# A change to a kernel

A Trainium2 kernel in Tile. Each change is traced through the code before it is run; then its result is given, and at the end why.

## The inputs

From the reference program:

~~~python
D_MODEL = 2048
BATCH = 1
SEQ = 1024
DEPTH = 1
PE_DIM = 256
MIX_WIDTH = D_MODEL
ML_WIDTH = MIX_WIDTH // 2
ML_HEADS = 4
ML_DV = ML_WIDTH // ML_HEADS
ML_DQK = ML_DV // 2
ML_QK = ML_HEADS * ML_DQK
ML_CONV = 4
ML_CHUNK = 64
HG_WIDTH = MIX_WIDTH - ML_WIDTH
HG_EXPAND = 128
HG_HEADS = HG_WIDTH // HG_EXPAND
HG_DV = HG_WIDTH // HG_HEADS
HG_FDIM = HG_HEADS * HG_EXPAND
HG_CHUNK = 64
EPS = 1e-6
SPLIT_SIZES = (ML_QK, ML_QK, ML_WIDTH, ML_WIDTH, ML_WIDTH, ML_HEADS, ML_HEADS,
               HG_FDIM, HG_FDIM, HG_WIDTH, HG_WIDTH)
IN_COLS = sum(SPLIT_SIZES)
kernel_name = "hymba_mlstm_hgrn2_block"
_drawn_inputs = setup_inputs
def setup_inputs(seed: int = 0) -> dict:
    key = jax.random.key(seed)
    ks = jax.random.split(key, 16)
    f32 = jnp.float32
    nrm = lambda k, shape, s: jax.random.normal(k, shape, f32) * s
    x = jax.random.normal(ks[0], (BATCH, SEQ, D_MODEL), f32)
    p = jax.random.normal(ks[1], (DEPTH, BATCH, SEQ, PE_DIM), f32)
    norm_w = 1.0 + nrm(ks[2], (DEPTH, D_MODEL), 0.05)
    w_in = nrm(ks[3], (DEPTH, D_MODEL, IN_COLS), D_MODEL ** -0.5)
    conv_w = nrm(ks[4], (DEPTH, ML_CONV, 2 * ML_QK), ML_CONV ** -0.5)
    conv_b = nrm(ks[5], (DEPTH, 2 * ML_QK), 0.02)
    ml_b_i = nrm(ks[6], (DEPTH, ML_HEADS), 0.1)
    ml_b_f = jnp.linspace(3.0, 6.0, ML_HEADS, dtype=f32)[None, :] + nrm(ks[7], (DEPTH, ML_HEADS), 0.1)
    ml_norm_w = 1.0 + nrm(ks[8], (DEPTH, ML_WIDTH), 0.05)
    hg_lb = nrm(ks[9], (DEPTH + 1, HG_FDIM), 0.1)
    hg_norm_w = 1.0 + nrm(ks[10], (DEPTH, HG_WIDTH), 0.05)
    w_out = nrm(ks[11], (DEPTH, MIX_WIDTH, D_MODEL), MIX_WIDTH ** -0.5)
    pe_norm_w = 1.0 + nrm(ks[12], (DEPTH, D_MODEL), 0.05)
    w_pg = nrm(ks[13], (DEPTH, D_MODEL, D_MODEL), D_MODEL ** -0.5)
    w_pe = nrm(ks[14], (DEPTH, PE_DIM, D_MODEL), PE_DIM ** -0.5)
    final_norm_w = 1.0 + nrm(ks[15], (D_MODEL,), 0.05)
    return {"x": x, "p": p, "norm_w": norm_w, "w_in": w_in, "conv_w": conv_w,
            "conv_b": conv_b, "ml_b_i": ml_b_i, "ml_b_f": ml_b_f, "ml_norm_w": ml_norm_w,
            "hg_lb": hg_lb, "hg_norm_w": hg_norm_w, "w_out": w_out, "pe_norm_w": pe_norm_w,
            "w_pg": w_pg, "w_pe": w_pe, "final_norm_w": final_norm_w}
def setup_inputs(seed=0):
    import zlib
    import numpy as np
    out = dict(_drawn_inputs(seed))
    spreads = {}
    factors = {'conv_b': 8.0,
     'ml_b_i': 200.0,
     'ml_norm_w': 6.327,
     'hg_norm_w': 3.356,
     'pe_norm_w': 27.984}
    for name, (base, spread) in spreads.items():
        noise = np.random.default_rng([zlib.crc32(name.encode()), seed]).standard_normal(out[name].shape)
        drawn = base * np.exp(spread * noise) if base else spread * noise
        out[name] = __import__('jax').numpy.asarray(drawn.astype(out[name].dtype))
    for name, factor in factors.items():
        out[name] = (out[name] * factor).astype(out[name].dtype)
    return out
~~~

## The kernel

This version passes the check below. Parts that the changes do not touch are left out, as marked.

~~~python
from contextlib import ExitStack
import numpy as np
import concourse.bass as bass
import concourse.tile as tile
from concourse import mybir
from concourse._compat import with_exitstack
F32 = mybir.dt.float32
F32R = mybir.dt.float32r
BF16 = mybir.dt.bfloat16
U32 = mybir.dt.uint32
AF = mybir.ActivationFunctionType
ALU = mybir.AluOpType
AX = mybir.AxisListType
P = 128
S = 1024
D = 2048
KT = D // P
HT = 512
NC = HT // P
EPS = 1e-6
AHEAD = 3
WP = 1056
BIG = 1e30
LEVELS = (1, 2, 4, 8, 16, 32, 64)
V_NORM, V_PEN, V_MLN, V_HGN, V_LB, V_CW, V_CB, V_END = 0, 16, 32, 40, 48, 64, 96, 104
@with_exitstack
def hybrid_layer(ctx: ExitStack, tc, x, xT, pT, w_blk, w_v0, w_out, w_pg, w_pe, vec, gb, fnw,
                 ident_in, causal_in, lmask_in, out):
    nc = tc.nc
    PS = bass.MemoryType.PSUM
    const = ctx.enter_context(tc.tile_pool(name="const", bufs=1))
    upool = ctx.enter_context(tc.tile_pool(name="upool", bufs=17))
    stage = ctx.enter_context(tc.tile_pool(name="stage", bufs=3))
    wpool = ctx.enter_context(tc.tile_pool(name="wpool", bufs=3))
    small = ctx.enter_context(tc.tile_pool(name="small", bufs=3))
    pj = ctx.enter_context(tc.tile_pool(name="pj", bufs=4, space=PS))
    mx = ctx.enter_context(tc.tile_pool(name="mx", bufs=4, space=PS))
    mixctx = ExitStack()
    mix = mixctx.enter_context(tc.tile_pool(name="mix", bufs=1))
    def psj(name):
        return pj.tile([P, 512], F32, tag="pj", name=name)
    def psm(name):
        return mx.tile([P, 512], F32, tag="mx", name=name)
    vec_sb = const.tile([P, V_END], F32, name="vec_sb")
    nc.sync.dma_start(out=vec_sb, in_=vec)
    ident = const.tile([P, P], F32, name="ident")
    nc.sync.dma_start(out=ident, in_=ident_in)
    causal = const.tile([P, P], F32, name="causal")
    nc.sync.dma_start(out=causal, in_=causal_in)
    lmask = mix.tile([P, len(LEVELS), 64], U32, name="lmask")
    nc.sync.dma_start(out=lmask, in_=lmask_in)
    gb_sb = const.tile([4, 2], F32, name="gb_sb")
    nc.sync.dma_start(out=gb_sb, in_=gb)
    neghalf = const.tile([P, 8], F32, name="neghalf")
    nc.vector.memset(neghalf, -0.5)
    ones = const.tile([P, P], F32, name="ones")
    nc.vector.memset(ones, 1.0)
    lb = const.tile([P, 8], F32, name="lb")
    oml = const.tile([P, 8], F32, name="oml")
    l0 = vec_sb[:, V_LB:V_LB + 8]
    l1 = vec_sb[:, V_LB + 8:V_LB + 16]
    lt = const.tile([P, 4, 8], F32, name="lt")
    nc.vector.tensor_tensor(out=lt[:, 0], in0=l0, in1=l1, op=ALU.max)
    nc.vector.tensor_tensor(out=lt[:, 1], in0=l0, in1=lt[:, 0], op=ALU.subtract)
    nc.vector.tensor_tensor(out=lt[:, 2], in0=l1, in1=lt[:, 0], op=ALU.subtract)
    nc.scalar.activation(out=lt[:, 1:3], in_=lt[:, 1:3], func=AF.Exp)
    nc.vector.tensor_tensor(out=lt[:, 3], in0=lt[:, 1], in1=lt[:, 2], op=ALU.add)
    nc.vector.reciprocal(out=lt[:, 3], in_=lt[:, 3])
    nc.vector.tensor_tensor(out=lb, in0=lt[:, 1], in1=lt[:, 3], op=ALU.mult)
    nc.vector.tensor_scalar(out=oml, in0=lb, scalar1=-1.0, scalar2=1.0, op0=ALU.mult, op1=ALU.add)
    mcar = const.tile([4, 1], F32, name="mcar")
    nc.vector.memset(mcar, 0.0)
    ctail = const.tile([P, 8, 3], F32, name="ctail")
    nc.vector.memset(ctail, 0.0)
    rst = mix.tile([4, HT], F32, name="rst")
    nc.vector.memset(rst, 1.0)
    nc.vector.memset(rst.rearrange("p (c t) -> p c t", t=P)[:, :, 0:1], 0.0)
    state_c = [None] * 4
    state_s = [None] * 8
    y_dram = [[tc.dram_tile([P, HT], F32, name=f"y_{h}_{k}") for k in range(KT)] for h in range(2)]
    h_dram = [tc.dram_tile([P, D], F32, name=f"h_{t}") for t in range(8)]
    def split(dst_hi, dst_lo, src):
        nc.scalar.copy(out=dst_hi, in_=src)
        nc.vector.tensor_tensor(out=dst_lo, in0=src, in1=dst_hi.bitcast(F32), op=ALU.subtract)
    def rstd_of(ss, n, width, name, tag="rstd"):
        r = small.tile([P, width], F32, tag=tag, name=name)
        nc.vector.tensor_scalar(out=r, in0=ss, scalar1=1.0 / n, scalar2=EPS, op0=ALU.mult, op1=ALU.add)
        nc.gpsimd.tensor_tensor(out=r, in0=r, in1=neghalf[:, 0:width], op=ALU.pow)
        return r
    w_order, w_tiles = [], []
    for half in range(2):
        for b in range(32):
            for pc in range(4):
                src = w_v0 if b == 0 else w_blk[b - 1]
                w_order.append((f"{half}_{b}_{pc}", src[:, pc * 4:(pc + 1) * 4, :]))
    for half in range(2):
        for cb in range(4):
            for pc in range(8):
                w_order.append((f"o{half}_{cb}_{pc}", w_out[cb, :, pc * 2:(pc + 1) * 2, :]))
        for cb in range(4):
            for pref in ("a", "b") if half == 1 and cb == 3 else ("",):
                w_order.append((f"{pref}e{half}_{cb}", w_pe[cb]))
                for pc in range(8):
                    w_order.append((f"{pref}g{half}_{cb}_{pc}", w_pg[cb, :, pc * 2:(pc + 1) * 2, :]))
    def next_piece():
        nm, src = w_order[len(w_tiles)]
        n = src.shape[1] * src.shape[2]
        raw = wpool.tile([P, WP], F32, tag="wraw", name=f"raw_{nm}")[:, 0:n]
        nc.sync.dma_start(out=raw, in_=src.rearrange("p k c -> p (k c)"))
        hl = wpool.tile([P, 2, WP], F32R, tag="whl", name=f"hl_{nm}")[:, :, 0:n]
        split(hl[:, 0], hl[:, 1], raw)
        w_tiles.append((nm, hl))
    def load_piece(name):
        while len(w_tiles) < len(w_order) and (len(w_tiles) < AHEAD or w_order[len(w_tiles) - AHEAD][0] != name):
            next_piece()
        return dict(w_tiles[-AHEAD - 4:])[name]
    def prep_stats(half):
        ss = small.tile([P, NC, 4], F32, tag="ssx", name=f"ssx{half}")
        nc.vector.memset(ss, 0.0)
        W = 1024 if half == 0 else 512
        for t in range(NC):
            for j in range(D // W):
                src = x[half * HT + t * P:half * HT + (t + 1) * P, j * W:(j + 1) * W]
                if half == 0:
                    xs = mix.tile([P, 2, HT], F32, tag="qk", bufs=4, name=f"xs{t}_{j}").rearrange("p a b -> p (a b)")
                else:
                    xs = stage.tile([P, 512], F32, tag="xs", name=f"xs{half}_{t}_{j}")
                nc.sync.dma_start(out=xs, in_=src)
                if half == 0 and j == 0:
                    nc.vector.tensor_tensor_reduce(out=xs, in0=xs, in1=xs, scale=1.0, scalar=0.0, op0=ALU.mult,
                                                   op1=ALU.add, accum_out=ss[:, t, j:j + 1])
                else:
                    nc.scalar.activation(out=xs, in_=xs, func=AF.Square, accum_out=ss[:, t, j:j + 1])
        s4 = small.tile([P, NC], F32, tag="s4", name=f"s4x{half}")
        nc.vector.tensor_reduce(out=s4, in_=ss, axis=AX.X, op=ALU.add)
        r = rstd_of(s4, D, NC, f"rx{half}", tag="rstdx")
        dg = mix.tile([P, NC, P], F32, tag="dg", bufs=1, name=f"dgx{half}")
        nc.vector.tensor_tensor(out=dg, in0=ident.unsqueeze(1).broadcast_to([P, NC, P]),
                                in1=r.unsqueeze(2).broadcast_to([P, NC, P]), op=ALU.mult)
        pb = psm(f"rb{half}")
        nc.tensor.matmul(pb, lhsT=ones, rhs=dg.rearrange("p c t -> p (c t)"), start=True, stop=True)
        rb = mix.tile([P, 512], F32, tag="rb", bufs=2, name=f"rbs{half}")
        nc.vector.tensor_copy(out=rb, in_=pb)
        return r, rb
    def prep_u(half):
        us = []
        for k in range(KT):
            if half == 0 and k % 4 == 0 and k // 4 < AHEAD:
                next_piece()
            xt = stage.tile([P, HT], F32, tag="xs", name=f"xt{half}_{k}")
            nc.sync.dma_start(out=xt, in_=xT[k * P:(k + 1) * P, half * HT:(half + 1) * HT])
            u = upool.tile([P, 2, HT], F32R, tag="u", name=f"u{half}_{k}")
            w = vec_sb[:, V_NORM + k:V_NORM + k + 1]
            nc.scalar.activation(out=u[:, 0], in_=xt, func=AF.Copy, scale=w)
            nc.vector.scalar_tensor_tensor(out=u[:, 1], in0=xt, scalar=w, in1=u[:, 0].bitcast(F32),
                                           op0=ALU.mult, op1=ALU.subtract)
            us.append(u)
        return us
    def mm3(ps, ah, al, bh, bl, first, last):
        nc.tensor.matmul(ps, lhsT=ah, rhs=bh, start=first, stop=False)
        nc.tensor.matmul(ps, lhsT=ah, rhs=bl, start=False, stop=False)
        nc.tensor.matmul(ps, lhsT=al, rhs=bh, start=False, stop=last)
    def proj_ch(half, us, b):
        ps = [psj(f"pj{half}_{b}_{i}") for i in range(2)]
        for pc in range(4):
            hl = load_piece(f"{half}_{b}_{pc}")
            for kk in range(4):
                k = pc * 4 + kk
                for i in range(2):
                    sl = slice(kk * 256 + i * P, kk * 256 + (i + 1) * P)
                    mm3(ps[i], hl[:, 0, sl], hl[:, 1, sl], us[k][:, 0], us[k][:, 1], k == 0, k == KT - 1)
        return ps
    def proj_tok(half, us, b, n=256):
        ps = [psj(f"pt{half}_{b}_{i}") for i in range(NC)]
        for pc in range(4):
            hl = load_piece(f"{half}_{b}_{pc}")
            for kk in range(4):
                k = pc * 4 + kk
                sl = slice(kk * n, (kk + 1) * n)
                for t in range(NC):
                    ts = slice(t * P, (t + 1) * P)
                    mm3(ps[t][:, 0:n], us[k][:, 0, ts], us[k][:, 1, ts], hl[:, 0, sl], hl[:, 1, sl],
                        k == 0, k == KT - 1)
        return ps
    def gates(half, pv, rc):
        gp = small.tile([P, NC, 8], F32, tag="gp", name=f"gp{half}")
        for t in range(NC):
            nc.vector.tensor_scalar(out=gp[:, t], in0=pv[t][:, 256:264], scalar1=rc[:, t:t + 1], scalar2=None,
                                    op0=ALU.mult)
        prow = [psm(f"prow{half}_{i}") for i in range(2)]
        for i in range(2):
            for t in range(NC):
                nc.tensor.transpose(prow[i][0:4, t * P:(t + 1) * P], gp[:, t, i * 4:(i + 1) * 4], ident)
        g = []
        for i, (tag, bufs) in enumerate((("gate", 2), ("gate", 2), ("rowb", 1), ("h", 1))):
            gt = mix.tile([P, 2, HT], F32, tag=tag, bufs=bufs, name=f"grows{half}_{i}")
            g += [gt[0:4, 0], gt[0:4, 1]]
        ip, fp, t1, t2, t3, b_, m_, be = g
        nc.scalar.activation(out=ip, in_=prow[0][0:4, :], func=AF.Identity, bias=gb_sb[:, 0:1])
        nc.scalar.activation(out=fp, in_=prow[1][0:4, :], func=AF.Identity, bias=gb_sb[:, 1:2])
        nc.vector.scalar_tensor_tensor(out=t1, in0=fp, scalar=-1.0, in1=fp, op0=ALU.mult, op1=ALU.max)
        nc.scalar.activation(out=t1, in_=t1, func=AF.Exp, scale=-1.0)
        nc.vector.tensor_scalar(out=t2, in0=t1, scalar1=2.0, scalar2=None, op0=ALU.add)
        nc.vector.reciprocal(out=t2, in_=t2)
        nc.vector.tensor_tensor(out=t1, in0=t1, in1=t2, op=ALU.mult)
        nc.vector.tensor_tensor(out=t2, in0=t1, in1=t1, op=ALU.mult)
        nc.vector.tensor_scalar(out=t3, in0=t2, scalar1=1.0 / 17, scalar2=None, op0=ALU.mult)
        for n in (15, 13, 11, 9, 7, 5, 3):
            nc.vector.scalar_tensor_tensor(out=t3, in0=t3, scalar=1.0 / n, in1=t2, op0=ALU.add, op1=ALU.mult)
# ... lines 210 to 214 left out
        mp = small.tile([4, NC], F32, tag="mp", name=f"mp{half}")
# ... lines 216 to 227 left out
        alast = small.tile([4, NC], F32, tag="alast", name=f"alast{half}")
        nc.vector.tensor_copy(out=alast, in_=al.rearrange("p (c t) -> p c t", t=P)[:, :, P - 1])
        nc.vector.tensor_tensor(out=aw.rearrange("p (c t) -> p c t", t=P), in0=be.rearrange("p (c t) -> p c t", t=P),
                                in1=alast.unsqueeze(2).broadcast_to([4, NC, P]), op=ALU.add)
        stk = mix.tile([P, HT], F32, tag="y", bufs=2, name=f"stk{half}")[0:68]
        nc.vector.memset(stk, 0.0)
        nc.vector.tensor_copy(out=stk[0:4, :], in_=be)
        nc.scalar.activation(out=stk[32:36, :], in_=m_, func=AF.Exp, scale=-1.0)
        nc.scalar.activation(out=stk[64:68, :], in_=aw, func=AF.Exp)
        pc = psm(f"gcol{half}")
        for c in range(NC):
            nc.tensor.transpose(pc[:, c * 68:(c + 1) * 68], stk[:, c * P:(c + 1) * P], ident[0:68, 0:68])
        cols = mix.tile([P, NC, 68], F32, tag="gcols", bufs=2, name=f"gcols{half}")
        nc.vector.tensor_copy(out=cols, in_=pc[:, 0:NC * 68].rearrange("p (c r) -> p c r", r=68))
        rows = tc.dram_tile([4, 2, HT], F32, name=f"rows{half}")
        nc.sync.dma_start(out=rows[:, 0, :], in_=al)
        nc.sync.dma_start(out=rows[:, 1, :], in_=wi)
        return cols, rows
    def mlstm_unit(half, us, hd, rs, gc):
        rc, rb = rs
        n = f"{half}_{hd}"
        b0 = hd * 4
        pv = proj_tok(half, us, b0, 264 if hd == 0 else 256)
        vt = mix.tile([P, NC, 257], F32, tag="vt", bufs=2, name=f"vt{n}")
        nc.vector.memset(vt[:, :, 256:257], 1.0)
        for t in range(NC):
            nc.scalar.activation(out=vt[:, t, 0:256], in_=pv[t][:, 0:256], func=AF.Copy, scale=rc[:, t:t + 1])
        if hd == 0:
            gc = gates(half, pv, rc)
        cols, rows = gc
        rowb = mix.tile([P, 2, HT], F32, tag="rowb", bufs=1, name=f"rowb{n}")
        nc.sync.dma_start(out=rowb, in_=rows[hd:hd + 1, :, :].broadcast_to([P, 2, HT]))
        ab, wb = rowb[:, 0], rowb[:, 1]
        pqk = proj_ch(half, us, b0 + 1)
        raw = mix.tile([P, 2, HT + 3], F32, tag="raw", bufs=1, name=f"raw{n}")
        qk = mix.tile([P, 2, HT], F32, tag="qk", bufs=4, name=f"qk{n}")
        sg = mix.tile([P, 2, HT], F32, tag="sg", bufs=1, name=f"sg{n}")
        for i in range(2):
            ci = i * 4 + hd
            rw, cv = raw[:, i], qk[:, i]
            nc.vector.tensor_copy(out=rw[:, 0:3], in_=ctail[:, ci])
            nc.vector.tensor_tensor(out=rw[:, 3:], in0=pqk[i], in1=rb, op=ALU.mult)
            if half == 0:
                nc.vector.tensor_copy(out=ctail[:, ci], in_=rw[:, HT:HT + 3])
            def w(tap):
                o = V_CW + ci * 4 + tap
                return vec_sb[:, o:o + 1]
            cb = vec_sb[:, V_CB + ci:V_CB + ci + 1]
            nc.vector.tensor_scalar(out=cv, in0=rw[:, 0:HT], scalar1=w(0), scalar2=None, op0=ALU.mult)
            for tap in (1, 2, 3):
                nc.vector.scalar_tensor_tensor(out=cv, in0=rw[:, tap:tap + HT], scalar=w(tap), in1=cv,
                                               op0=ALU.mult, op1=ALU.add)
            nc.scalar.activation(out=sg[:, i], in_=cv, func=AF.Sigmoid, bias=cb)
            nc.vector.scalar_tensor_tensor(out=cv, in0=cv, scalar=cb, in1=sg[:, i], op0=ALU.add, op1=ALU.mult)
        q, k = qk[:, 0], qk[:, 1]
        nc.vector.tensor_scalar(out=k, in0=k, scalar1=float(P ** -0.5), scalar2=None, op0=ALU.mult)
        gate = mix.tile([P, 2, HT], F32, tag="gate", bufs=2, name=f"gate{n}")
        po = proj_ch(half, us, b0 + 2)
        for i in range(2):
            nc.vector.tensor_tensor(out=gate[:, i], in0=po[i], in1=rb, op=ALU.mult)
        nc.scalar.activation(out=gate, in_=gate, func=AF.Sigmoid)
        pz = proj_ch(half, us, b0 + 3)
        zz = mix.tile([P, 2, HT], F32, tag="tot", bufs=1, name=f"zz{n}")
        sz = mix.tile([P, 2, HT], F32, tag="sg", bufs=1, name=f"sz{n}")
        for i in range(2):
            nc.vector.tensor_tensor(out=zz[:, i], in0=pz[i], in1=rb, op=ALU.mult)
        nc.scalar.activation(out=sz, in_=zz, func=AF.Sigmoid)
        nc.vector.tensor_tensor(out=zz, in0=zz, in1=sz, op=ALU.mult)
        nc.vector.tensor_tensor(out=gate, in0=gate, in1=zz, op=ALU.mult)
        dq = mix.tile([P, 2 * NC, P], F32, tag="at", bufs=1, name=f"dq{n}")
        dm = dq[:, 0:NC]
        qh = dq[:, NC:].rearrange("p c t -> p (c t)")
        nc.vector.tensor_tensor(out=dm, in0=ab.rearrange("p (c t) -> p c t", t=P),
                                in1=causal.unsqueeze(1).broadcast_to([P, NC, P]), op=ALU.add)
        for c in range(NC):
            nc.scalar.activation(out=dm[:, c], in_=dm[:, c], func=AF.Exp, bias=cols[:, c, hd:hd + 1])
# ... lines 304 to 312 left out
        kh = mix.tile([P, 2 * NC, P], F32, tag="kh", bufs=1, name=f"kh{n}")[:, 0:NC]
        nc.vector.tensor_tensor(out=kh, in0=pkt.rearrange("p (c t) -> p c t", t=P),
                                in1=cols[:, :, 64 + hd:65 + hd].broadcast_to([P, NC, P]), op=ALU.mult)
        nc.vector.tensor_tensor(out=qh, in0=q, in1=wb, op=ALU.mult)
        h = mix.tile([P, 2, HT], F32, tag="h", bufs=1, name=f"h{n}").rearrange("p a b -> p (a b)").rearrange("p (c v) -> p c v", v=256)
        ss = small.tile([P, NC], F32, tag="s4", name=f"ssh{n}")
        for c in range(NC):
            ts = slice(c * P, (c + 1) * P)
            C = state_c[hd]
            pn = psm(f"pn{n}_{c}")
            nc.tensor.matmul(pn[:, 0:257], lhsT=dm[:, c], rhs=vt[:, c], start=True, stop=C is None)
            if C is not None:
                nc.tensor.matmul(pn[:, 0:257], lhsT=qh[:, ts], rhs=C, start=False, stop=True)
            if not (half == 1 and c == NC - 1):
                pu = psm(f"pu{n}_{c}")
                nc.tensor.matmul(pu[:, 0:257], lhsT=kh[:, c], rhs=vt[:, c], start=True, stop=True)
                Cn = mix.tile([P, 257], F32, tag=f"C{hd}", bufs=2, name=f"C{n}_{c}")
                if C is None:
                    nc.vector.tensor_copy(out=Cn, in_=pu[:, 0:257])
                else:
                    nc.vector.scalar_tensor_tensor(out=Cn, in0=C, scalar=wb[:, c * P + P - 1:c * P + P],
                                                   in1=pu[:, 0:257], op0=ALU.mult, op1=ALU.add)
                state_c[hd] = Cn
            r = small.tile([P, 1], F32, tag="r", name=f"r{n}_{c}")
            nc.scalar.activation(out=r, in_=pn[:, 256:257], func=AF.Abs)
            nc.vector.tensor_tensor(out=r, in0=r, in1=cols[:, c, 32 + hd:33 + hd], op=ALU.max)
            nc.vector.reciprocal(out=r, in_=r)
            nc.vector.tensor_scalar(out=h[:, c], in0=pn[:, 0:256], scalar1=r, scalar2=None, op0=ALU.mult)
            jk = mix.tile([P, 512], BF16, tag="junk", bufs=1, name=f"jkh{n}_{c}")
            nc.scalar.activation(out=jk[:, 0:256], in_=h[:, c], func=AF.Square, accum_out=ss[:, c:c + 1])
        r4 = rstd_of(ss, 256, NC, f"rh{n}")
        dg = mix.tile([P, NC, P], F32, tag="dg", bufs=1, name=f"dgh{n}")
        nc.vector.tensor_tensor(out=dg, in0=ident.unsqueeze(1).broadcast_to([P, NC, P]),
                                in1=r4.unsqueeze(2).broadcast_to([P, NC, P]), op=ALU.mult)
        for i in range(2):
            pt = psm(f"pth{n}_{i}")
            for c in range(NC):
                nc.tensor.matmul(pt[:, c * P:(c + 1) * P], lhsT=h[:, c, i * P:(i + 1) * P], rhs=dg[:, c],
                                 start=True, stop=True)
            kt = hd * 2 + i
            y = mix.tile([P, HT], F32, tag="y", bufs=2, name=f"y{n}_{i}")
            nc.vector.scalar_tensor_tensor(out=y, in0=pt, scalar=vec_sb[:, V_MLN + kt:V_MLN + kt + 1],
                                           in1=gate[:, i], op0=ALU.mult, op1=ALU.mult)
            nc.gpsimd.dma_start(out=y_dram[half][kt], in_=y)
        return gc
    def hgrn_unit(half, us, pr, rs):
        rc, rb = rs
        b0 = 16 + pr * 4
        n = f"{half}_{pr}"
        H2 = 2 * NC
        pv = proj_tok(half, us, b0)
        vt = mix.tile([P, NC, 257], F32, tag="vt", bufs=2, name=f"hv{n}")
        for t in range(NC):
            nc.scalar.activation(out=vt[:, t, 0:256], in_=pv[t][:, 0:256], func=AF.Copy, scale=rc[:, t:t + 1])
        def v_of(i, c):
            return vt[:, c, i * P:(i + 1) * P]
        q = mix.tile([P, 2, HT], F32, tag="qk", bufs=4, name=f"hq{n}")
        kG = mix.tile([P, 2, HT], F32, tag="qk", bufs=4, name=f"kg{n}")
        f = mix.tile([P, 2, HT + 3], F32, tag="raw", bufs=1, name=f"f{n}")
        f = f.rearrange("p a b -> p (a b)")[:, 0:2 * HT].rearrange("p (a b) -> p a b", b=HT)
        gate = mix.tile([P, 2, HT], F32, tag="gate", bufs=2, name=f"hgate{n}")
        for i in range(2):
# ... lines 375 to 377 left out
            sg = mix.tile([P, 2, HT], F32, tag="sg", bufs=1, name=f"hs{n}_{i}")
# ... lines 379 to 386 left out
        sg = mix.tile([P, 2, HT], F32, tag="sg", bufs=1, name=f"hsg{n}")
# ... lines 388 to 393 left out
        at = mix.tile([P, H2, P], F32, tag="at", bufs=1, name=f"at{n}")
# ... lines 395 to 402 left out
        T = f.rearrange("p a b -> p (a b)")
        tot = mix.tile([P, 2, HT], F32, tag="tot", bufs=1, name=f"tot{n}").rearrange("p a b -> p (a b)")
        toff = 0
        for li, s in enumerate(LEVELS):
            nb = P // (2 * s)
            M = 64 if s == 64 else P
# ... lines 409 to 429 left out
            T = Tn
            toff += nblk
        kh = mix.tile([P, H2, P], F32, tag="kh", bufs=1, name=f"hkh{n}")
        prev = [[None] * NC, [None] * NC]
        for i in range(2):
# ... lines 435 to 444 left out
            for c in range(NC):
# ... lines 446 to 448 left out
                Sn = mix.tile([P, P], F32, tag=f"S{hd}", bufs=1, name=f"Sh{n}_{i}_{c}") if c == NC - 1 else \
                    mix.tile([P, P], F32, tag="Sw", bufs=6, name=f"Sw{n}_{i}_{c}")
# ... lines 451 to 456 left out
        ss = small.tile([P, H2], F32, tag="ss8", name=f"hss{n}")
        pos = []
        for i in range(2):
# ... lines 460 to 469 left out
            for c in range(NC):
                jk = mix.tile([P, 512], BF16, tag="junk", bufs=1, name=f"hjk{n}_{i}_{c}")
# ... lines 472 to 474 left out
        hn = mix.tile([P, H2, P], F32, tag="h", bufs=1, name=f"hn{n}")
        for i in range(2):
            hd = pr * 2 + i
            nc.vector.tensor_tensor(out=hn[:, i * NC:(i + 1) * NC], in0=pos[i].rearrange("p (c t) -> p c t", t=P),
                                    in1=r8[:, i * NC:(i + 1) * NC].unsqueeze(2).broadcast_to([P, NC, P]), op=ALU.mult)
            pt = psm(f"hpt{n}_{i}")
            for c in range(NC):
                nc.tensor.transpose(pt[:, c * P:(c + 1) * P], hn[:, i * NC + c], ident)
            y = mix.tile([P, HT], F32, tag="y", bufs=2, name=f"hy{n}_{i}")
            nc.vector.scalar_tensor_tensor(out=y, in0=pt, scalar=vec_sb[:, V_HGN + hd:V_HGN + hd + 1],
                                           in1=gate[:, i], op0=ALU.mult, op1=ALU.mult)
            nc.gpsimd.dma_start(out=y_dram[half][8 + hd], in_=y)
    rs = None
    for half in range(2):
        us = prep_u(half)
        if rs is None:
            rs = prep_stats(0)
        gc = None
        for hd in range(4):
            gc = mlstm_unit(half, us, hd, rs, gc)
        nrs = prep_stats(1) if half == 0 else None
        for pr in range(4):
            hgrn_unit(half, us, pr, rs)
        rs = nrs
    mixctx.close()
    tl = ctx.enter_context(tc.tile_pool(name="tl", bufs=1, reuse_waits="tile"))
    for half in range(2):
        ys = []
        for k in range(KT):
            yr = stage.tile([P, HT], F32, tag="xs", name=f"yr{half}_{k}")
            nc.sync.dma_start(out=yr, in_=y_dram[half][k])
            y = upool.tile([P, 2, HT], F32R, tag="u", name=f"ys{half}_{k}")
            split(y[:, 0], y[:, 1], yr)
            ys.append(y)
        pp = tl.tile([P, 2, 2 * HT], F32R, tag="pp", bufs=1, name=f"pp{half}")
        for kk in range(2):
            pr_ = stage.tile([P, HT], F32, tag="xs", name=f"praw{half}_{kk}")
# ... lines 512 to 514 left out
        ss = small.tile([P, NC, 4], F32, tag="ssx", name=f"ss2_{half}")
        for cb in range(4):
            ps = [psj(f"po{half}_{cb}_{t}") for t in range(NC)]
            for pc in range(8):
                hl = load_piece(f"o{half}_{cb}_{pc}")
                for kk in range(2):
                    k = pc * 2 + kk
                    for t in range(NC):
                        ts = slice(t * P, (t + 1) * P)
                        sl = slice(kk * 512, (kk + 1) * 512)
                        mm3(ps[t], ys[k][:, 0, ts], ys[k][:, 1, ts], hl[:, 0, sl], hl[:, 1, sl], k == 0, k == KT - 1)
            hts = []
            for t in range(NC):
                tt = half * NC + t
                cs = slice(cb * 512, (cb + 1) * 512)
                xr = tl.tile([P, 512], F32, tag="xr", bufs=4, name=f"xr{half}_{cb}_{t}")
                nc.sync.dma_start(out=xr, in_=x[tt * P:(tt + 1) * P, cs])
                ht = tl.tile([P, 512], F32, tag="ht", bufs=4, name=f"ht{half}_{cb}_{t}")
                nc.vector.tensor_tensor(out=ht, in0=ps[t], in1=xr, op=ALU.add)
                jk = tl.tile([P, 512], BF16, tag="junk2", bufs=1, name=f"jk2{half}_{cb}_{t}")
                nc.scalar.activation(out=jk, in_=ht, func=AF.Square, accum_out=ss[:, t, cb:cb + 1])
                nc.gpsimd.dma_start(out=h_dram[tt][:, cs], in_=ht)
                hts.append(ht)
            for j in range(4):
                k = cb * 4 + j
                pt = psm(f"pht{half}_{k}")
                for t in range(NC):
                    nc.tensor.transpose(pt[:, t * P:(t + 1) * P], hts[t][:, j * P:(j + 1) * P], ident)
                hn = tl.tile([P, 2, HT], F32R, tag="hn2", bufs=16, name=f"hnt{half}_{k}")
                pw = vec_sb[:, V_PEN + k:V_PEN + k + 1]
                nc.scalar.activation(out=hn[:, 0], in_=pt, func=AF.Copy, scale=pw)
                nc.vector.scalar_tensor_tensor(out=hn[:, 1], in0=pt, scalar=pw, in1=hn[:, 0].bitcast(F32),
                                               op0=ALU.mult, op1=ALU.subtract)
                hns[k] = hn
        s4 = small.tile([P, NC], F32, tag="s4", name=f"s42_{half}")
        nc.vector.tensor_reduce(out=s4, in_=ss, axis=AX.X, op=ALU.add)
        r2 = rstd_of(s4, D, NC, f"r2_{half}")
        ss3 = small.tile([P, NC, 4], F32, tag="ssx", name=f"ss3_{half}")
        h2 = [[None] * 4 for t in range(NC)]
        def gate_block(cb, ts_, pref):
# ... lines 555 to 565 left out
            for pc in range(8):
                hl = load_piece(f"{pref}g{half}_{cb}_{pc}")
                for kk in range(2):
                    k = pc * 2 + kk
                    for t in ts_:
                        ts = slice(t * P, (t + 1) * P)
                        sl = slice(kk * 512, (kk + 1) * 512)
                        mm3(ps[t], hns[k][:, 0, ts], hns[k][:, 1, ts], hl[:, 0, sl], hl[:, 1, sl], k == 0, k == KT - 1)
            fb = tl.tile([P, 512], F32, tag="fb", bufs=1, name=f"fb{pref}{half}_{cb}")
            nc.sync.dma_start(out=fb, in_=fnw[:, cs].broadcast_to([P, 512]))
            for t in ts_:
                tt = half * NC + t
                hr = tl.tile([P, 512], F32, tag="xr", bufs=4, name=f"hr{half}_{cb}_{t}")
                nc.sync.dma_start(out=hr, in_=h_dram[tt][:, cs])
                gt = tl.tile([P, 512], F32, tag="ht", bufs=4, name=f"gt{half}_{cb}_{t}")
                nc.scalar.activation(out=gt, in_=ps[t], func=AF.Sigmoid, scale=r2[:, t:t + 1])
                nc.vector.tensor_tensor(out=gt, in0=pe_sb[t], in1=gt, op=ALU.mult)
                if h2[t][cb] is None:
                    h2t = upool.tile([P, 2, HT], F32, tag="u", name=f"h2_{half}_{cb}_{t}")
                    c0 = cb - cb % 2
                    h2[t][c0], h2[t][c0 + 1] = h2t[:, 0], h2t[:, 1]
                hh = h2[t][cb]
                nc.vector.tensor_tensor(out=hh, in0=gt, in1=hr, op=ALU.add)
                jk = tl.tile([P, 512], BF16, tag="junk2", bufs=1, name=f"jk3{half}_{cb}_{t}")
                nc.scalar.activation(out=jk, in_=hh, func=AF.Square, accum_out=ss3[:, t, cb:cb + 1])
                nc.vector.tensor_tensor(out=hh, in0=hh, in1=fb, op=ALU.mult)
                if cb == 3:
                    s1 = small.tile([P, 1], F32, tag="s1", name=f"s1_{half}_{t}")
                    nc.vector.tensor_reduce(out=s1, in_=ss3[:, t], axis=AX.X, op=ALU.add)
                    r3 = rstd_of(s1, D, 1, f"r3_{half}_{t}")
                    for c in range(4):
# ... lines 597 to 599 left out
                        else:
                            nc.scalar.activation(out=ho, in_=ho, func=AF.Copy, scale=r3)
                        nc.sync.dma_start(out=out[tt * P:(tt + 1) * P, c * 512:(c + 1) * 512], in_=ho)
        for cb in range(4):
            if half == 1 and cb == 3:
                gate_block(cb, (0, 1), "a")
                gate_block(cb, (2, 3), "b")
            else:
                gate_block(cb, range(NC), "")
def _layout(inp):
    f = np.float32
    x = np.ascontiguousarray(np.asarray(inp["x"])[0])
    w = np.asarray(inp["w_in"])[0]
    cols = []
    for h in range(4):
        cols.append([(1024 + h * 256, 256)])
        cols.append([(h * 128, 128), (512 + h * 128, 128)])
        cols.append([(2048 + h * 256, 256)])
        cols.append([(3072 + h * 256, 256)])
    for p in range(4):
        q, fg, i, g = 4104 + p * 256, 5128 + p * 256, 6152 + p * 256, 7176 + p * 256
        cols.append([(i, 256)])
        cols.append([(q, 128), (fg, 128)])
        cols.append([(q + 128, 128), (fg + 128, 128)])
        cols.append([(g, 256)])
    v0 = np.empty((P, KT, 264), f)
    v0[:, :, 0:256] = w[:, 1024:1280].reshape(KT, P, 256).transpose(1, 0, 2)
    v0[:, :, 256:264] = w[:, 4096:4104].reshape(KT, P, 8).transpose(1, 0, 2)
    blk = np.empty((31, P, KT, 256), f)
    for b, cs in enumerate(cols[1:]):
        o = 0
        for c, n in cs:
            blk[b, :, :, o:o + n] = w[:, c:c + n].reshape(KT, P, n).transpose(1, 0, 2)
            o += n
    def blocks(m, kt):
        return np.ascontiguousarray(np.asarray(m)[0].reshape(kt, P, 4, 512).transpose(2, 1, 0, 3))
    vec = np.empty((P, V_END), f)
    vec[:, V_NORM:V_NORM + 16] = np.asarray(inp["norm_w"])[0].reshape(16, P).T
    vec[:, V_PEN:V_PEN + 16] = np.asarray(inp["pe_norm_w"])[0].reshape(16, P).T
    vec[:, V_MLN:V_MLN + 8] = np.asarray(inp["ml_norm_w"])[0].reshape(8, P).T
    vec[:, V_HGN:V_HGN + 8] = np.asarray(inp["hg_norm_w"])[0].reshape(8, P).T
    vec[:, V_LB:V_LB + 16] = np.asarray(inp["hg_lb"]).reshape(16, P).T
    vec[:, V_CW:V_CW + 32] = np.asarray(inp["conv_w"])[0].reshape(4, 8, P).transpose(2, 1, 0).reshape(P, 32)
    vec[:, V_CB:V_CB + 8] = np.asarray(inp["conv_b"])[0].reshape(8, P).T
    gb = np.stack([np.asarray(inp["ml_b_i"])[0], np.asarray(inp["ml_b_f"])[0]], axis=1)
    ident = np.eye(P, dtype=f)
    jj, tt = np.meshgrid(np.arange(P), np.arange(P), indexing="ij")
    causal = np.where(jj <= tt, 0.0, -BIG).astype(f)
# ... lines 648 to 661 left out
def kernel(**inputs):
# ... lines 663 to 666 left out
    for name, a in _layout(inputs).items():
        arrays[f"in_{name}_dram"] = a
        args.append(nc.dram_tensor(f"in_{name}_dram", a.shape, mybir.dt.from_np(a.dtype), kind="ExternalInput").ap())
    args.append(nc.dram_tensor("out_0_dram", (S, D), F32, kind="ExternalOutput").ap())
# ... lines 671 to 675 left out
~~~

## The check

Each version is built for the chip and then run in the instruction-level simulator with its race detector on. The run must end, and the outputs must be finite and agree with the reference within bounds. A version can fail by a data race, a semaphore race, a deadlock, NaN or inf, wrong values, a read of memory that it has not written, or a refusal by the build. The simulator fills memory that was never written with NaN and refuses most reads of bytes that still belong to an earlier tile. Tile gives a tile its slot at its first write; tiles of one tag take their slots in the order in which the code first writes them, while other ready work may be reordered; a deadlock over slots is found when the kernel is built. The race detector takes semaphore waits and drains, with what follows from them, as order. Queue order serves between TensorE's matmuls and transposes, except in the row-tile case below; on another engine it does not order a compute instruction's write after an earlier compute instruction's read, whatever the distance. It also counts as data races, when nothing orders them, two engines on one PSUM bank and 32-partition quadrant, reads included; two matmuls from different row tiles of one tiling mode into one bank and quadrant; and two Pool instructions in which different Q7 cores both read or both write the same 16 partitions, the cores being counted from each operand's start partition. A wait on an engine's compute instruction covers its earlier compute instructions. Most reads of SBUF or PSUM bytes last written under another tensor's name are refused, padding included.

## Change 1, to the kernel above

~~~diff
--- before.py
+++ after.py
@@ -35,6 +35,8 @@
     small = ctx.enter_context(tc.tile_pool(name="small", bufs=3))
     pj = ctx.enter_context(tc.tile_pool(name="pj", bufs=4, space=PS))
     mx = ctx.enter_context(tc.tile_pool(name="mx", bufs=4, space=PS))
+    mlctx = ExitStack()
+    mlp = mlctx.enter_context(tc.tile_pool(name="mlp", bufs=1, side="right"))
     mixctx = ExitStack()
     mix = mixctx.enter_context(tc.tile_pool(name="mix", bufs=1))
     def psj(name):
@@ -44,13 +46,9 @@
     vec_sb = const.tile([P, V_END], F32, name="vec_sb")
     nc.sync.dma_start(out=vec_sb, in_=vec)
     ident = const.tile([P, P], F32, name="ident")
-    nc.sync.dma_start(out=ident, in_=ident_in)
     causal = const.tile([P, P], F32, name="causal")
-    nc.sync.dma_start(out=causal, in_=causal_in)
     lmask = mix.tile([P, len(LEVELS), 64], U32, name="lmask")
-    nc.sync.dma_start(out=lmask, in_=lmask_in)
     gb_sb = const.tile([4, 2], F32, name="gb_sb")
-    nc.sync.dma_start(out=gb_sb, in_=gb)
     neghalf = const.tile([P, 8], F32, name="neghalf")
     nc.vector.memset(neghalf, -0.5)
     ones = const.tile([P, P], F32, name="ones")
@@ -72,7 +70,7 @@
     nc.vector.memset(mcar, 0.0)
     ctail = const.tile([P, 8, 3], F32, name="ctail")
     nc.vector.memset(ctail, 0.0)
-    rst = mix.tile([4, HT], F32, name="rst")
+    rst = mlp.tile([4, HT], F32, name="rst")
     nc.vector.memset(rst, 1.0)
     nc.vector.memset(rst.rearrange("p (c t) -> p c t", t=P)[:, :, 0:1], 0.0)
     state_c = [None] * 4
@@ -91,7 +89,7 @@
     for half in range(2):
         for b in range(32):
             for pc in range(4):
-                src = w_v0 if b == 0 else w_blk[b - 1]
+                src = w_v0 if b == 2 else w_blk[b]
                 w_order.append((f"{half}_{b}_{pc}", src[:, pc * 4:(pc + 1) * 4, :]))
     for half in range(2):
         for cb in range(4):
@@ -144,11 +142,21 @@
         return r, rb
     def prep_u(half):
         us = []
+        spare = ("at", "kh", "tot", "sg", "h", "gate", "gate", "raw")
         for k in range(KT):
-            if half == 0 and k % 4 == 0 and k // 4 < AHEAD:
-                next_piece()
-            xt = stage.tile([P, HT], F32, tag="xs", name=f"xt{half}_{k}")
-            nc.sync.dma_start(out=xt, in_=xT[k * P:(k + 1) * P, half * HT:(half + 1) * HT])
+            if half == 0:
+                if k % 4 == 0 and k // 4 < AHEAD:
+                    next_piece()
+                if k % 2 == 0:
+                    tag = spare[k // 2]
+                    xt2 = mix.tile([P, 2, HT + 3] if tag == "raw" else [P, 2, HT], F32, tag=tag,
+                                   bufs=2 if tag == "gate" else 1, name=f"xt{half}_{k}")
+                    xt2 = xt2.rearrange("p a b -> p (a b)")[:, 0:2 * HT].rearrange("p (a b) -> p a b", b=HT)
+                    nc.sync.dma_start(out=xt2, in_=xT[k * P:(k + 2) * P, 0:HT].rearrange("(a p) t -> p a t", p=P))
+                xt = xt2[:, k % 2]
+            else:
+                xt = stage.tile([P, HT], F32, tag="xs", name=f"xt{half}_{k}")
+                nc.sync.dma_start(out=xt, in_=xT[k * P:(k + 1) * P, half * HT:(half + 1) * HT])
             u = upool.tile([P, 2, HT], F32R, tag="u", name=f"u{half}_{k}")
             w = vec_sb[:, V_NORM + k:V_NORM + k + 1]
             nc.scalar.activation(out=u[:, 0], in_=xt, func=AF.Copy, scale=w)
@@ -156,6 +164,11 @@
                                            op0=ALU.mult, op1=ALU.subtract)
             us.append(u)
         return us
+    def load_consts():
+        nc.sync.dma_start(out=ident, in_=ident_in)
+        nc.sync.dma_start(out=causal, in_=causal_in)
+        nc.sync.dma_start(out=lmask, in_=lmask_in)
+        nc.sync.dma_start(out=gb_sb, in_=gb)
     def mm3(ps, ah, al, bh, bl, first, last):
         nc.tensor.matmul(ps, lhsT=ah, rhs=bh, start=first, stop=False)
         nc.tensor.matmul(ps, lhsT=ah, rhs=bl, start=False, stop=False)
@@ -193,7 +206,7 @@
                 nc.tensor.transpose(prow[i][0:4, t * P:(t + 1) * P], gp[:, t, i * 4:(i + 1) * 4], ident)
         g = []
         for i, (tag, bufs) in enumerate((("gate", 2), ("gate", 2), ("rowb", 1), ("h", 1))):
-            gt = mix.tile([P, 2, HT], F32, tag=tag, bufs=bufs, name=f"grows{half}_{i}")
+            gt = (mlp if tag == "rowb" else mix).tile([P, 2, HT], F32, tag=tag, bufs=bufs, name=f"grows{half}_{i}")
             g += [gt[0:4, 0], gt[0:4, 1]]
         ip, fp, t1, t2, t3, b_, m_, be = g
         nc.scalar.activation(out=ip, in_=prow[0][0:4, :], func=AF.Identity, bias=gb_sb[:, 0:1])
@@ -237,28 +250,20 @@
         pc = psm(f"gcol{half}")
         for c in range(NC):
             nc.tensor.transpose(pc[:, c * 68:(c + 1) * 68], stk[:, c * P:(c + 1) * P], ident[0:68, 0:68])
-        cols = mix.tile([P, NC, 68], F32, tag="gcols", bufs=2, name=f"gcols{half}")
+        cols = mlp.tile([P, NC, 68], F32, tag="gcols", bufs=2, name=f"gcols{half}")
         nc.vector.tensor_copy(out=cols, in_=pc[:, 0:NC * 68].rearrange("p (c r) -> p c r", r=68))
         rows = tc.dram_tile([4, 2, HT], F32, name=f"rows{half}")
         nc.sync.dma_start(out=rows[:, 0, :], in_=al)
         nc.sync.dma_start(out=rows[:, 1, :], in_=wi)
         return cols, rows
     def mlstm_unit(half, us, hd, rs, gc):
-        rc, rb = rs
         n = f"{half}_{hd}"
         b0 = hd * 4
-        pv = proj_tok(half, us, b0, 264 if hd == 0 else 256)
-        vt = mix.tile([P, NC, 257], F32, tag="vt", bufs=2, name=f"vt{n}")
-        nc.vector.memset(vt[:, :, 256:257], 1.0)
-        for t in range(NC):
-            nc.scalar.activation(out=vt[:, t, 0:256], in_=pv[t][:, 0:256], func=AF.Copy, scale=rc[:, t:t + 1])
-        if hd == 0:
-            gc = gates(half, pv, rc)
-        cols, rows = gc
-        rowb = mix.tile([P, 2, HT], F32, tag="rowb", bufs=1, name=f"rowb{n}")
-        nc.sync.dma_start(out=rowb, in_=rows[hd:hd + 1, :, :].broadcast_to([P, 2, HT]))
-        ab, wb = rowb[:, 0], rowb[:, 1]
-        pqk = proj_ch(half, us, b0 + 1)
+        pqk = proj_ch(half, us, b0)
+        if rs is None:
+            load_consts()
+            rs = prep_stats(0)
+        rc, rb = rs
         raw = mix.tile([P, 2, HT + 3], F32, tag="raw", bufs=1, name=f"raw{n}")
         qk = mix.tile([P, 2, HT], F32, tag="qk", bufs=4, name=f"qk{n}")
         sg = mix.tile([P, 2, HT], F32, tag="sg", bufs=1, name=f"sg{n}")
@@ -282,10 +287,21 @@
         q, k = qk[:, 0], qk[:, 1]
         nc.vector.tensor_scalar(out=k, in0=k, scalar1=float(P ** -0.5), scalar2=None, op0=ALU.mult)
         gate = mix.tile([P, 2, HT], F32, tag="gate", bufs=2, name=f"gate{n}")
-        po = proj_ch(half, us, b0 + 2)
+        po = proj_ch(half, us, b0 + 1)
         for i in range(2):
             nc.vector.tensor_tensor(out=gate[:, i], in0=po[i], in1=rb, op=ALU.mult)
         nc.scalar.activation(out=gate, in_=gate, func=AF.Sigmoid)
+        pv = proj_tok(half, us, b0 + 2, 264 if hd == 0 else 256)
+        vt = mix.tile([P, NC, 257], F32, tag="vt", bufs=2, name=f"vt{n}")
+        nc.vector.memset(vt[:, :, 256:257], 1.0)
+        for t in range(NC):
+            nc.scalar.activation(out=vt[:, t, 0:256], in_=pv[t][:, 0:256], func=AF.Copy, scale=rc[:, t:t + 1])
+        if hd == 0:
+            gc = gates(half, pv, rc)
+        cols, rows = gc
+        rowb = mlp.tile([P, 2, HT], F32, tag="rowb", bufs=1, name=f"rowb{n}")
+        nc.sync.dma_start(out=rowb, in_=rows[hd:hd + 1, :, :].broadcast_to([P, 2, HT]))
+        ab, wb = rowb[:, 0], rowb[:, 1]
         pz = proj_ch(half, us, b0 + 3)
         zz = mix.tile([P, 2, HT], F32, tag="tot", bufs=1, name=f"zz{n}")
         sz = mix.tile([P, 2, HT], F32, tag="sg", bufs=1, name=f"sz{n}")
@@ -326,7 +342,7 @@
             if not (half == 1 and c == NC - 1):
                 pu = psm(f"pu{n}_{c}")
                 nc.tensor.matmul(pu[:, 0:257], lhsT=kh[:, c], rhs=vt[:, c], start=True, stop=True)
-                Cn = mix.tile([P, 257], F32, tag=f"C{hd}", bufs=2, name=f"C{n}_{c}")
+                Cn = mlp.tile([P, 257], F32, tag=f"C{hd}", bufs=2, name=f"C{n}_{c}")
                 if C is None:
                     nc.vector.tensor_copy(out=Cn, in_=pu[:, 0:257])
                 else:
@@ -354,7 +370,7 @@
             nc.vector.scalar_tensor_tensor(out=y, in0=pt, scalar=vec_sb[:, V_MLN + kt:V_MLN + kt + 1],
                                            in1=gate[:, i], op0=ALU.mult, op1=ALU.mult)
             nc.gpsimd.dma_start(out=y_dram[half][kt], in_=y)
-        return gc
+        return gc, rs
     def hgrn_unit(half, us, pr, rs):
         rc, rb = rs
         b0 = 16 + pr * 4
@@ -487,12 +503,13 @@
     rs = None
     for half in range(2):
         us = prep_u(half)
-        if rs is None:
-            rs = prep_stats(0)
         gc = None
         for hd in range(4):
-            gc = mlstm_unit(half, us, hd, rs, gc)
+            gc, rs = mlstm_unit(half, us, hd, rs, gc)
         nrs = prep_stats(1) if half == 0 else None
+        if half == 1:
+            mlctx.close()
+            xh = ctx.enter_context(tc.tile_pool(name="xh", bufs=4, side="right", reuse_waits="tile"))
         for pr in range(4):
             hgrn_unit(half, us, pr, rs)
         rs = nrs
@@ -527,9 +544,9 @@
             for t in range(NC):
                 tt = half * NC + t
                 cs = slice(cb * 512, (cb + 1) * 512)
-                xr = tl.tile([P, 512], F32, tag="xr", bufs=4, name=f"xr{half}_{cb}_{t}")
+                xr = xh.tile([P, 512], F32, tag="xr", name=f"xr{half}_{cb}_{t}")
                 nc.sync.dma_start(out=xr, in_=x[tt * P:(tt + 1) * P, cs])
-                ht = tl.tile([P, 512], F32, tag="ht", bufs=4, name=f"ht{half}_{cb}_{t}")
+                ht = xh.tile([P, 512], F32, tag="ht", name=f"ht{half}_{cb}_{t}")
                 nc.vector.tensor_tensor(out=ht, in0=ps[t], in1=xr, op=ALU.add)
                 jk = tl.tile([P, 512], BF16, tag="junk2", bufs=1, name=f"jk2{half}_{cb}_{t}")
                 nc.scalar.activation(out=jk, in_=ht, func=AF.Square, accum_out=ss[:, t, cb:cb + 1])
@@ -575,9 +592,9 @@
             nc.sync.dma_start(out=fb, in_=fnw[:, cs].broadcast_to([P, 512]))
             for t in ts_:
                 tt = half * NC + t
-                hr = tl.tile([P, 512], F32, tag="xr", bufs=4, name=f"hr{half}_{cb}_{t}")
+                hr = xh.tile([P, 512], F32, tag="xr", name=f"hr{half}_{cb}_{t}")
                 nc.sync.dma_start(out=hr, in_=h_dram[tt][:, cs])
-                gt = tl.tile([P, 512], F32, tag="ht", bufs=4, name=f"gt{half}_{cb}_{t}")
+                gt = xh.tile([P, 512], F32, tag="ht", name=f"gt{half}_{cb}_{t}")
                 nc.scalar.activation(out=gt, in_=ps[t], func=AF.Sigmoid, scale=r2[:, t:t + 1])
                 nc.vector.tensor_tensor(out=gt, in0=pe_sb[t], in1=gt, op=ALU.mult)
                 if h2[t][cb] is None:
@@ -612,9 +629,9 @@
     w = np.asarray(inp["w_in"])[0]
     cols = []
     for h in range(4):
-        cols.append([(1024 + h * 256, 256)])
         cols.append([(h * 128, 128), (512 + h * 128, 128)])
         cols.append([(2048 + h * 256, 256)])
+        cols.append([(1024 + h * 256, 256)])
         cols.append([(3072 + h * 256, 256)])
     for p in range(4):
         q, fg, i, g = 4104 + p * 256, 5128 + p * 256, 6152 + p * 256, 7176 + p * 256
@@ -625,8 +642,8 @@
     v0 = np.empty((P, KT, 264), f)
     v0[:, :, 0:256] = w[:, 1024:1280].reshape(KT, P, 256).transpose(1, 0, 2)
     v0[:, :, 256:264] = w[:, 4096:4104].reshape(KT, P, 8).transpose(1, 0, 2)
-    blk = np.empty((31, P, KT, 256), f)
-    for b, cs in enumerate(cols[1:]):
+    blk = np.empty((32, P, KT, 256), f)
+    for b, cs in enumerate(cols):
         o = 0
         for c, n in cs:
             blk[b, :, :, o:o + n] = w[:, c:c + n].reshape(KT, P, n).transpose(1, 0, 2)
~~~

### Trace

1. Hunks, in order.
   - A pool `mlp` opens on `side="right"`.
   - The four constant DMAs (`ident`, `causal`, `lmask`, `gb_sb`) leave the top.
   - `rst` moves to `mlp`.
   - `w_order` takes `w_v0` at b == 2 and `w_blk[b]` otherwise.
   - `prep_u(0)` loads x in pairs into `mix` tags `at, kh, tot, sg, h, gate, gate, raw`.
   - `load_consts` is new.
   - In `gates`, the `rowb` tile moves to `mlp`; `gcols` moves too.
   - `mlstm_unit` runs qk first (block b0), then the output gate (b0+1), then v and `gates` (b0+2), then z (b0+3). `prep_stats(0)` moves inside it.
   - `Cn` moves to `mlp`, and the unit returns `gc, rs`.
   - The main loop closes `mlp` in half 1 and opens `xh`.
   - `xr`, `ht`, `hr` and `gt` move from `tl` to `xh`.
   - `_layout` reorders `cols` and makes `blk` 32 deep.

2. Weight order against layout. `cols` per head is now qk, 2048.., 1024.., 3072... The kernel uses b0 for `pqk`, b0+1 for `po`, b0+2 for `pv` and b0+3 for `pz`, which matches. For head 0, `pv` uses b = 2 with n = 264, and `w_order` supplies `w_v0` there: 4*264 = 1056 = `WP`. For b = 6, 10 and 14, `w_blk[b]` holds 1024 + h*256. `blk` has 32 entries, so b = 31 is in range, and `blk[2]` is filled though unused. hgrn's blocks start at 16, as before. The weight mapping is right.

3. Constants moved. Does anything read `ident`, `causal`, `lmask` or `gb_sb` before its DMA is issued? Before `load_consts()` come the `lb` arithmetic (`vec_sb`, still loaded at the top), `prep_u(0)` (`vec_sb`, `xT`) and `proj_ch(0, us, 0)` (weights and u). The first `ident` reader is `dg` in `prep_stats(0)`, called on the line after `load_consts()`. `gb_sb` is read in `gates`, `causal` at `dm`, and `lmask` has its slot untouched until then. These reads follow the writes.

4. `prep_u(0)` staging. Each `xt2` is 2*512*4 = 4096 bytes per partition. `at` is [P, 8, 128] F32 = 4096, as are `kh`, `tot`, `sg`, `h` and `gate`; `raw` is 2*515*4 = 4120 and the view takes 1024 elements. At k = 0 tag `at`, at k = 10 and 12 the two `gate` slots, at k = 14 `raw`. `next_piece` runs at k = 0, 4 and 8, three times as before. The DMA maps `(a p) t` with a = 2 to `xt2[:, a]`, so `xt2[:, k % 2]` is row block k. All readers are the two u instructions, with no later dependence, so these slots are freed without waiting on the mLSTM. No cycle arises here.

5. `prep_stats(0)` after the first projection. It uses tag `qk` (4 slots, eight `xs` tiles, each consumed at once), `dg`, `rb` and one `mx` bank. The two banks of `pqk` are in `pj`. Afterwards `pqk[i]` is multiplied by `rb`. Nothing in `prep_stats` needs `pqk` released. `rs` is returned for heads 1 to 3, and half 1 gets `nrs`.

6. Pool lifetimes. `mlp` per partition, before padding: `rst` 2048, `rowb` 4096, `gcols` 2*1088 = 2176, C four tags * 2 * 1028 = 8224; sum 16544. `xh`: two tags * 4 * 2048 = 16384, which fits within the freed bytes. The left side holds `mix` meanwhile and is not touched by the close. `mlctx.close()` comes after `mlstm_unit(1, .., 3)`; the printed hgrn lines name no `mlp` tile, though part of hgrn_unit is left out. `rst` has 4 partitions, matching the gate rows. No overlap shows here.

7. Tags inside the reordered `mlstm_unit`. The move changes which tiles are alive when `gates` runs, so each tag that `gates` uses needs a count. Its row tiles are listed as
   `(("gate", 2), ("gate", 2), ("rowb", 1), ("h", 1))`:
   `grows_0` = ip, fp on `gate`; `grows_1` = t1, t2 on `gate`; `grows_2` = t3, b_ on `rowb`; `grows_3` = m_, be on `h`.
   - `rowb`: `rowb{n}` is first written after `gates`, so its one slot is free at `gates`.
   - `h`: the x staging in `h` has been read, and `h{n}` comes later.
   - `y`: `stk` takes one of two slots, with no earlier holder in half 0.
   - `gate`: two slots. This is the tag to count.

8. Before the change, head 0 ran `gates` first, with `gate0_0` written only afterwards; the two slots went to `grows0_0` and `grows0_1`, which then retired. After the change the text reads
   `gate = mix.tile([P, 2, HT], F32, tag="gate", bufs=2, name=f"gate{n}")`,
   `po = proj_ch(half, us, b0 + 1)`,
   `nc.vector.tensor_tensor(out=gate[:, i], in0=po[i], in1=rb, op=ALU.mult)`,
   and only later `gc = gates(half, pv, rc)`. First writes on tag `gate` in half 0 are then: two x staging tiles (retired), `gate0_0`, `grows0_0`, `grows0_1`.

9. Can `gate0_0` be released before `grows0_1` is written? Its later accesses are
   `nc.vector.tensor_tensor(out=gate, in0=gate, in1=zz, op=ALU.mult)` and, last,
   `nc.vector.scalar_tensor_tensor(out=y, in0=pt, ..., in1=gate[:, i], ...)`.
   `pt` is a matmul on `h`, which comes from `pn`, which takes `dm` as lhsT; `dm` has `bias=cols[:, c, hd:hd + 1]` and `ab` from `rowb`, loaded from `rows`. `cols` and `rows` are the results of `gates`. So `gate0_0` lives until after `gates` is finished.

10. Can `grows0_0` be released before `grows0_1` is written? The first write of `grows0_1` is
    `nc.vector.scalar_tensor_tensor(out=t1, in0=fp, scalar=-1.0, in1=fp, op0=ALU.mult, op1=ALU.max)`,
    which reads `fp`, held in `grows0_0`. So `grows0_0` must be live at that instruction. Slot count there: `gate0_0` one, `grows0_0` one, `grows0_1` needs a third; the tag has two.

11. Could reordering escape it? First writes of one tag keep code order, so `gate0_0` takes its slot before the grows tiles; moving the z work early does not remove the final `y` read. `t1` waits for `gate0_0`'s release, that waits for `y`, that waits for `cols`, which goes through `be`, `m_` and `aw` after the log series on t1 and t2. Some lines of `gates` are left out, but the transposes of `stk` (`be`, `m_`, `aw`) and the DMAs of `al` and `wi` follow in its printed end, and the shortage sits at the printed `t1` line itself. The cycle closes for head 0 in half 0 on every schedule.

12. Weighing. Weights, constants, staging and the right-hand pools hold on the printed lines. The tag `gate` needs three live tiles in two slots at `t1` in head 0, with a circular dependence, and a deadlock over slots is found while the kernel is built, before any value or race is judged. The forecast is a deadlock.

Verdict before the run: it deadlocks (chance of passing: 3 in 100).

### Result

The version deadlocked.

~~~text
DeadlockException: Deadlock detected!
Tile vt0_2_2229 (needed by I-2230, InstMemset from kernel.py::296) is waiting for a slot of tag 'vt' of pool 'mix' (bufs=2); all of that tag's slots are held by vt0_0_745, vt0_1_1520.
Tile u1_1_6429 (needed by I-6430, InstActivation from kernel.py::162) is waiting for a slot of tag 'u' of pool 'upool' (bufs=17); all of that tag's slots are held by u0_0_159, u0_10_209, u0_11_212, u0_12_217, u0_13_220, u0_14_225, u0_15_228, u0_1_162, u0_2_167, u0_3_170, u0_4_180, u0_5_183, u0_6_188, u0_7_191, u0_8_201, u0_9_204, u1_0_6424.
Tile xt1_4_6442 (needed by I-6443, InstDMACopy from kernel.py::159) is waiting for a slot of tag 'xs' of pool 'stage' (bufs=3); all of that tag's slots are held by xt1_1_6427, xt1_2_6432, xt1_3_6437.
Tile grows0_1_767 (needed by I-772, InstTensorScalarPtr from kernel.py::214) is waiting for a slot of tag 'gate' of pool 'mix' (bufs=2); all of that tag's slots are held by gate0_0_407, grows0_0_766.
Tile raw0_3_2578 (needed by I-2581, InstTensorCopy from kernel.py::273) is waiting for a slot of tag 'raw' of pool 'mix' (bufs=1); all of that tag's slots are held by raw0_2_1869.
Tile pt0_6_2_1306 (needed by I-1319, InstMatmult from kernel.py::173) is waiting for a slot of tag 'pj' of pool 'pj' (bufs=4); all of that tag's slots are held by pj0_5_0_1183, pj0_5_1_1184, pt0_6_0_1304, pt0_6_1_1305.
Tile hl_0_6_3_1363 (needed by I-1364, InstTensorCopy from kernel.py::81) is waiting for a slot of tag 'whl' of pool 'wpool' (bufs=3); all of that tag's slots are held by hl_0_6_0_1245, hl_0_6_1_1274, hl_0_6_2_1310.
Tile raw_0_7_2_1530 (needed by I-1531, InstDMACopy from kernel.py::107) is waiting for a slot of tag 'wraw' of pool 'wpool' (bufs=3); all of that tag's slots are held by raw_0_6_3_1361, raw_0_7_0_1414, raw_0_7_1_1467.
If the tiles on a line above must be live at the same time, raise bufs= for their tag or give some of them another tag.
[cut]
~~~

## Trying a fix

Step 10 found it: `grows0_1_767` waits on tag `gate`, `bufs=2`, whose slots `gate0_0_407` and `grows0_0_766` hold. The repair can house t1 and t2 elsewhere. Tag `at` has equal size, and its next tile `dq` needs `rows` from `gates` anyway.

~~~diff
--- before.py
+++ after.py
@@ -206,5 +206,5 @@
                 nc.tensor.transpose(prow[i][0:4, t * P:(t + 1) * P], gp[:, t, i * 4:(i + 1) * 4], ident)
         g = []
-        for i, (tag, bufs) in enumerate((("gate", 2), ("gate", 2), ("rowb", 1), ("h", 1))):
+        for i, (tag, bufs) in enumerate((("gate", 2), ("at", 1), ("rowb", 1), ("h", 1))):
             gt = (mlp if tag == "rowb" else mix).tile([P, 2, HT], F32, tag=tag, bufs=bufs, name=f"grows{half}_{i}")
             g += [gt[0:4, 0], gt[0:4, 1]]
~~~

At `t1`, tag `gate` then holds `gate0_0` and `grows0_0`, two tiles in two slots. The `at` slot is free: in half 0 its x staging tile has been read, in half 1 the last hgrn `at` tile has. No space is added, since both tiles take 4096 bytes. The left-out lines of `gates` likely use no tile of tag `at`. The order in which `mlp` and `mix` close is the remaining risk. Chance of passing: 87 in 100.

The patched version passed the check.

The run bears out the count: with t1 and t2 on `at`, the build finishes and the check passes. The patch cures the fault for the check; the patched version was not run on a chip. The forecast guessed at left-out lines of `gates`. The whole reordering stays. In half 1 t1 waits for the last hgrn `at` tile, and in both halves head 0's `dq` waits for t1 and t2. Tag `kh`, of equal size, would serve by the same count on the printed lines.

## Why change 1 failed

The deciding rule comes from the check's text: a tile gets its slot at its first write, and tiles of one tag take theirs in code order. A tile first written before a helper therefore keeps its slot throughout the helper if its last read needs the helper's result. In the original kernel `gates` ran before `gate{n}` was first written, so both slots were there for the row tiles, which retired first.

On a chip. The build stops while the instructions are being ordered, so no program exists and nothing reaches a chip.

The trace in hindsight. Steps 9 and 10 decided it, and both hold. Step 11 passed over left-out lines of `gates` and said so; the shortage itself is on printed lines. A recount of `mlp` agrees: 2048 + 4096 + 2176 + 8224 = 16544 bytes before padding. The patched version passed with one row tile's tag changed, so the weights, constants, staging and right-hand pools of steps 2 to 6 pass the check together with it, though no run tested any of them alone.

To carry over. When a change moves a tile's first write ahead of a helper that borrows the same tag, count the live tiles of that tag inside the helper, and check whether the earlier tile's last read depends on the helper's result.
